# Transformer layer: mLSTM and convolution mixing, product-key experts, gated embedding projection

A Trainium2 kernel in raw Bass, and a series of changes to it. Each change is traced through the code, then its result is given.

SP streams `w_in`, `w_out`, `wq` and `w_gate` in quarters through the four `raw` slots; the scalar engine rounds each half into `w_hi`, Pool forms the remainder in `w_lo`, and the tensor engine multiplies both parts into PSUM. In the expert stage the slots go in groups of four: the vector engine copies index lists from `expert`, Pool gathers U and V rows by indirect DMA, the vector engine forms dot products, the scalar engine applies Gelu, and the tensor engine adds the V rows scaled by `v_diag`. Group g's `dot_products` run ahead of group g - 1's `diagonals`, with `par` choosing one of two buffers. The engines are ordered by counting semaphores, several of which hold a starting count, such as the G that `pe.sem_inc(v_used, G)` adds. The sum is then normalised, transposed and multiplied with `w_gate`, and `pT` is multiplied with `w_proj`, for the last gated addition.

## The inputs

The reference program's inputs, by name, type and shape:

~~~text
x: float32 [1, 256, 2048]
p: float32 [1, 1, 256, 256]
norm_mix_g: float32 [1, 2048]
w_in: float32 [1, 2048, 7176]
conv_w: float32 [1, 3, 1024]
mlstm_gate_b: float32 [1, 8]
mlstm_norm_g: float32 [1, 1024]
w_out: float32 [1, 2048, 2048]
norm_ffn_g: float32 [1, 2048]
peer_wq: float32 [1, 2048, 2048]
peer_keys: float32 [1, 8, 2, 128, 128]
peer_u: float32 [1, 16384, 2048]
peer_v: float32 [1, 16384, 2048]
norm_ple_g: float32 [1, 2048]
ple_w_gate: float32 [1, 2048, 2048]
ple_w_proj: float32 [1, 256, 2048]
norm_final_g: float32 [2048]
~~~

## The kernel

This version passes the check below. Parts that the changes do not touch are left out, as marked.

~~~python
from contextlib import ExitStack
import concourse.bass as bass
from concourse import mybir
F32 = mybir.dt.float32
F32R = mybir.dt.float32r
U32 = mybir.dt.uint32
ALU = mybir.AluOpType
ACT = mybir.ActivationFunctionType
AX = mybir.AxisListType
P = 128
D = 2048
S = 256
TT = S // P
KT = D // P
KQ = KT // 4
NB = 512
ROUND = 2 * NB
CONV = 1024
TAPS = 3
H, HD = 4, 256
HW = HD + 1
CT = CONV // P
PH, TOPK, NK = 8, 16, 128
CAND = TOPK * TOPK
SLOTS = PH * TOPK
PLE = 256
PT = PLE // P
EPS = 1e-6
FAR = -3.0e38
G = 4
GROUPS = SLOTS // G
RING = 4
KH = KQ // 2
HALVES = 2
SPLIT = 4
EARLY = 4
UNITS = TT * PH - EARLY
UNIT_STEPS = 29
Q_AT, B_AT, GATES_AT = 3072, 0, 7168
BLOCKS_OUT, BLOCKS_WQ, BLOCKS_PLE = 4, 4, 4
class Count:
    def __init__(self, engine, sem):
        self.engine, self.sem, self.n, self.steps = engine, sem, 0, 0
    def done(self, instruction):
        instruction.then_inc(self.sem, 1)
        self.n, self.steps = self.n + 1, self.steps + 1
    def wait(self):
        self.engine.wait_ge(self.sem, self.n)
    def wait_apart(self, passed):
        self.wait()
        self.engine.sem_inc(passed, 1)
def build(nc, x, p, g_mix, w_in, conv_w, gate_b, g_mlstm, w_out, g_ffn, wq, keys, u_tab, v_tab,
          g_ple, w_gate, w_proj, g_final, out):
    ctx = ExitStack()
    with ctx:
        def sb(name, shape, dt=F32):
            return ctx.enter_context(nc.sbuf_tensor(name, shape, dt))
        def sem(name):
            return ctx.enter_context(nc.semaphore(name))
# ... lines 60 to 68 left out
        def view(size, pattern, **sizes):
            v = big[:, at[0]:at[0] + size].rearrange(pattern, **sizes)
            at[0] += size
            return v
# ... lines 73 to 117 left out
        gb = sb("gb", [P, 2 * H])
        eps = sb("eps", [P, 1])
        sq_part = sb("sq_part", [P, TT, 4])
        sq_sum = sb("sq_sum", [P, TT])
        root = sb("root", [P, TT])
        rstd = sb("rstd", [P, TT])
        gates = sb("gates", [P, TT, 2 * H])
        abs_f = sb("abs_f", [P, TT, H])
        exp_f = sb("exp_f", [P, TT, H])
        log_f = sb("log_f", [P, TT, H])
        lf = sb("lf", [P, TT, H])
        bcum = sb("bcum", [P, TT, H])
        e_in = sb("e_in", [P, TT, H])
# ... lines 131 to 162 left out
        ps = [ctx.enter_context(nc.psum_tensor(f"ps{i}", [P, NB], F32)) for i in range(8)]
# ... lines 164 to 219 left out
        idx_u_ready = sem("idx_u_ready")
        idx_v_ready = sem("idx_v_ready")
        gate_c = sem("gate_c")
        u_in = [sem(f"u_in{i}") for i in range(G)]
        v_in = [sem(f"v_in{i}") for i in range(G)]
        u_used = sem("u_used")
        v_used = sem("v_used")
        act_ready = sem("act_ready")
        diag_ready = sem("diag_ready")
        peer_out = sem("peer_out")
        ple_mm = sem("ple_mm")
        sig_out = sem("sig_out")
        ple_used = sem("ple_used")
        ple_added = sem("ple_added")
        out_ready = sem("out_ready")
        stored = [sem(f"stored{t}") for t in range(TT)]
        act_c = sem("act_c")
        dve_c = sem("dve_c")
        pool_c = sem("pool_c")
        passed_v, passed_p, passed_s = sem("passed_v"), sem("passed_p"), sem("passed_s")
        OUT0, WQ0, PLE0 = 14, 18, 22
        Y_STEPS = (0, 2, 1, 3)
        ORDER_IN, ORDER_OUT = (0, 1, 2, 3), (2, 3, 0, 1)
        def through(n):
            return SPLIT + HALVES * RING * (n + 1)
        def tr_bank(norm, s):
            return ps[4 * (s // 4) + s % 4] if norm == 2 else ps[4 + s % 4]
        block = ctx.enter_context(nc.Block())
        @block.sync
        def _(sp):
            sp.dma_start(h[:, 0, :], x[0:P, :]).then_inc(x_in[0], 16)
            sp.dma_start(g_rows, g_mix.to_broadcast([P, D])).then_inc(gain_in[0], 16)
            sp.dma_start(h[:, 1, :], x[P:2 * P, :]).then_inc(x_in[1], 16)
            def load(slot, n, src, quarter, col):
                sp.wait_ge(lo_ready, n * HALVES + HALVES)
                sp.sem_inc(passed_s, 1)
                sp.dma_start(raw[slot], src.rearrange("(k p) n -> p k n", p=P)
                             [:, quarter * KQ:(quarter + 1) * KQ, bass.ds(col, NB)]).then_inc(raw_in[slot], 16)
            def stream(src, at, blocks, block0, order=ORDER_IN):
                with sp.Fori(0, blocks) as i:
                    for j, quarter in enumerate(order):
                        load(j, i * RING + (block0 * RING + j), src, quarter, i * NB + at)
            stream(w_in, Q_AT, 8, 0)
            stream(w_in, B_AT, 6, 8)
            stream(w_out, 0, BLOCKS_OUT, OUT0, ORDER_OUT)
            sp.wait_ge(conv_v, 2)
            sp.dma_start(g_rows, g_ffn.to_broadcast([P, D])).then_inc(gain_in[1], 16)
            stream(wq, 0, BLOCKS_WQ, WQ0)
            for j in range(2):
                load(j, PLE0 * RING + j, w_gate, j, 0)
            sp.wait_ge(now_used, UNITS + 1)
            sp.dma_start(ple_rows, g_ple.to_broadcast([P, D])).then_inc(gain_in[2], 16)
            sp.wait_ge(v_used, G + TT * SLOTS)
            sp.dma_start(wp, w_proj.rearrange("(k p) n -> p k n", p=P)).then_inc(wp_in, 16)
            for j in range(2, RING):
                load(j, PLE0 * RING + j, w_gate, j, 0)
            sp.dma_start(g_rows, g_final.to_broadcast([P, D])).then_inc(final_in, 16)
            stream(w_gate, NB, BLOCKS_PLE - 1, PLE0 + 1)
            for t in range(TT):
                for n, half in enumerate((slice(0, D // 2), slice(D // 2, D))):
                    sp.wait_ge(out_ready, 2 * t + n + 1)
                    sp.dma_start(out[t * P:(t + 1) * P, half], xn[:, t, half]).then_inc(stored[t], 16)
            for t in range(TT):
                sp.wait_ge(stored[t], 2 * 16)
        @block.gpsimd
        def _(pool):
            step = Count(pool, pool_c)
            step.done(pool.memset(ident[:, :], 0.0))
            step.done(pool.memset(ones[:, :], 1.0))
            step.done(pool.memset(mask[:, :], 0.0))
            step.done(pool.memset(eps[:, :], EPS))
            step.done(pool.memset(vS[:, :, :, HD:HW], 1.0))
            step.done(pool.memset(expert[:, TT * SLOTS:TT * SLOTS + 2 * G], 0))
            step.wait()
            pool.affine_select(out=ident[:, :], in_=ident[:, :], compare_op=ALU.not_equal, fill=1.0,
                               base=0, pattern=[[-1, P]], channel_multiplier=1).then_inc(consts, 1)
            pool.affine_select(out=tri, in_=ones[:, :], compare_op=ALU.is_ge, fill=0.0,
                               base=0, pattern=[[1, P]], channel_multiplier=-1).then_inc(consts, 1)
            pool.affine_select(out=mask[:, :], in_=mask[:, :], compare_op=ALU.is_ge, fill=FAR,
                               base=0, pattern=[[-1, P]], channel_multiplier=1).then_inc(consts, 1)
            pool.affine_select(out=last_row, in_=ones[:, :], compare_op=ALU.is_ge, fill=0.0,
                               base=-(P - 1), pattern=[[0, P]], channel_multiplier=1).then_inc(consts, 1)
            pool.iota(iota16[:, :], pattern=[[1, TOPK]], base=0, channel_multiplier=0,
                      allow_small_or_imprecise_dtypes=True).then_inc(consts, 1)
            def make_lo(n, slot):
                for part in range(HALVES):
                    buffer = (HALVES * slot + part) % SPLIT
                    pool.wait_ge(hi_ready, n * HALVES + (part + 1))
                    pool.tensor_tensor(w_lo[buffer][:, :, :], raw[slot][:, part * KH:(part + 1) * KH, :],
                                       w_hi[buffer][:, :, :].bitcast(F32), ALU.subtract).then_inc(lo_ready, 1)
            def gather_u(par, g):
                pool.wait_ge(idx_u_ready, g + 1)
                pool.wait_ge(u_used, g * G + G)
                pool.sem_inc(passed_p, 1)
                for s in range(G):
                    pool.indirect_dma_start(
                        out=u_rows[s], out_offset=None, in_=u_tab[:, :],
                        in_offset=bass.IndirectOffsetOnAxis(ap=idx_u[par][:, s:s + 1], axis=0),
                    ).then_inc(u_in[s], 16)
            def gather_v(par, g):
                pool.wait_ge(idx_v_ready, g + 1)
                for s in range(G):
                    pool.wait_ge(v_used, g * G + (s + 1))
                    pool.sem_inc(passed_p, 1)
                    pool.indirect_dma_start(
                        out=v_rows[s], out_offset=None, in_=v_tab[:, :],
                        in_offset=bass.IndirectOffsetOnAxis(ap=idx_v[par][:, s:s + 1], axis=0),
                    ).then_inc(v_in[s], 16)
            with pool.Fori(0, PLE0 - 1) as i:
                for j in range(RING):
# ... lines 330 to 334 left out
            for j in range(2):
                make_lo(PLE0 * RING + j, j)
            pool.wait_ge(lo_ready, HALVES * RING * (PLE0 + 1))
            gather_v(0, 0)
            with pool.Fori(1, TT * GROUPS // 2) as i:
# ... lines 340 to 349 left out
        def _(pe):
# ... lines 351 to 359 left out
            def transpose_norm(norm, tiles=(0, 1)):
                for t in tiles:
                    for q in range(4):
                        if q % 2 == 0:
                            pe.wait_ge(xn_ready, (norm * TT + t) * 2 + q // 2 + 1)
                        s = 4 * t + q
                        if t and norm != 2:
                            pe.wait_ge(xT_v, norm * 8 + s - 3)
                        for j in range(4):
                            last = nc.tensor.transpose(tr_bank(norm, s)[:, j * P:(j + 1) * P],
                                                       xn[:, t, (4 * q + j) * P:(4 * q + j + 1) * P], ident[:, :])
                        last.then_inc(tr_mm, 1)
            def wait_half(i, block0, half):
                pe.wait_ge(lo_ready, i * (HALVES * RING) + (HALVES * RING * (block0 + 1) + half + 1))
            def channel_block(b, i, block0, halves=(0, HALVES * RING)):
                for j in range(*halves):
                    wait_half(i, block0, j)
                    hi, lo = w_hi[j % SPLIT], w_lo[j % SPLIT]
                    for c in range(4):
                        out_c = ps[2 * b + c // 2][:, c % 2 * S:(c % 2 + 1) * S]
                        for k in range(KH):
                            kk = j * KH + k
                            nc.tensor.matmul(out_c, lo[:, k, c * P:(c + 1) * P], xT_hi[:, kk, :],
                                             start=(kk == 0 and c % 2 == 0), stop=False)
                            nc.tensor.matmul(out_c, hi[:, k, c * P:(c + 1) * P], xT_lo[:, kk, :],
                                             start=False, stop=False)
                            last = nc.tensor.matmul(out_c, hi[:, k, c * P:(c + 1) * P], xT_hi[:, kk, :],
                                                    start=False, stop=(kk == KT - 1 and c % 2 == 1))
                    last.then_inc(half_used, 1)
            def token_block(b, i, block0, order=ORDER_IN):
                for j in range(HALVES * RING):
                    quarter = order[j // HALVES]
                    wait_half(i, block0, j)
                    if order == ORDER_OUT and j % HALVES == 0:
                        if quarter >= 2:
                            pe.wait_ge(yT_v, 2 * (quarter - 1))
                        else:
                            pe.wait_ge(conv_v, quarter + 1)
                    hi, lo = w_hi[j % SPLIT], w_lo[j % SPLIT]
                    for t in range(TT):
                        for k in range(KH):
                            kk = quarter * KQ + j % HALVES * KH + k
                            nc.tensor.matmul(ps[2 * b + t][:, :], xT_lo[:, kk, t * P:(t + 1) * P], hi[:, k, :],
                                             start=(j == 0 and k == 0), stop=False)
                            nc.tensor.matmul(ps[2 * b + t][:, :], xT_hi[:, kk, t * P:(t + 1) * P], lo[:, k, :],
                                             start=False, stop=False)
                            last = nc.tensor.matmul(ps[2 * b + t][:, :], xT_hi[:, kk, t * P:(t + 1) * P], hi[:, k, :],
                                                    start=False, stop=(j == HALVES * RING - 1 and k == KH - 1))
                    last.then_inc(half_used, 1)
# ... lines 409 to 417 left out
            rows = TAPS * CT
            nc.tensor.transpose(ps[5][:, 0:rows], stack[:, :], ident[0:rows, 0:rows]).then_inc(setup_mm, 1)
            pe.wait_ge(small_in[4], 16)
            for t in range(TT):
# ... lines 422 to 443 left out
            nc.tensor.matmul(ps[4][:, 384:392], tri, lf[:, :, :].rearrange("p a h -> p (a h)"),
                             start=True, stop=True).then_inc(setup_mm, 1)
            pe.wait_ge(free_v, 4 + 8)
            for a in range(TT):
# ... lines 448 to 459 left out
            last.then_inc(mix_mm, 1)
            def tokens(first, last):
                with pe.Fori(first, last) as i:
                    for b in range(2):
                        pe.wait_ge(free_v, i * 4 + (2 * b + 10))
                        token_block(b, i * 2, 4 + b)
            tokens(0, 1)
            pe.wait_ge(mb_ready, 1)
            nc.tensor.matmul(ps[4][:, 0:2 * H], last_row, mb[:, :], start=True, stop=True).then_inc(mix_mm, 1)
            tokens(1, 2)
            pe.wait_ge(m_ready, 1)
# ... lines 471 to 483 left out
            for n in range(2 * H):
                if n >= 4:
                    pe.wait_ge(bank_a, n - 3)
                nc.tensor.matmul(ps[(4 + n) % 8][:, 0:HW], kN[:, n // 2, n % 2 * P:(n % 2 + 1) * P],
                                 vS[:, 0, n // 2, :], start=True, stop=True).then_inc(bank_mm, 1)
            for hh in range(H):
                if hh % 2 == 0:
# ... lines 491 to 502 left out
            pe.wait_ge(bank_v, 8)
            def rounds(first, last):
                with pe.Fori(first, last) as i:
                    for b in range(2):
                        pe.wait_ge(free_v, i * 4 + (2 * b + 18))
                        channel_block(b, i * 2, 8 + b)
# ... lines 509 to 523 left out
            def scores(b, i):
                pe.wait_ge(q_out, i * 4 + (2 * b + 2))
                pe.wait_ge(scores_out, i * 2 + (b + 1))
                for t in range(TT):
                    for c in range(4):
                        last = nc.tensor.matmul(
                            ps[4 + 2 * b + t][:, c * P:(c + 1) * P], q_heads[b][:, c, t * P:(t + 1) * P],
                            keysT[:, bass.ds(i * 8 + (4 * b + c), 1), :].rearrange("p a n -> p (a n)"),
                            start=(c == 0), stop=(c == 3))
                last.then_inc(scores_mm, 1)
            with pe.Fori(0, 2) as i:
                channel_block(0, i * 2, WQ0)
                channel_block(1, i * 2, WQ0 + 1, (0, HALVES))
                scores(0, i)
                channel_block(1, i * 2, WQ0 + 1, (HALVES, HALVES * RING))
                scores(1, i)
            pe.wait_ge(scores_mm, BLOCKS_WQ)
            pe.sem_inc(v_used, G)
            def add_rows(t, first, last):
                with pe.Fori(first, last) as i:
                    for par in range(2):
                        g = i * 2 + par
                        for s in range(G):
                            pe.wait_ge(v_in[s], g * 16 + 16)
                            pe.wait_ge(diag_ready, g * G + (s + 1))
                            for n in range(4):
                                last_mm = nc.tensor.matmul(ps[4 * t + n][:, :], v_diag[s],
                                                           v_rows[s][:, n * NB:(n + 1) * NB],
                                                           start=False, stop=True, skip_group_check=True)
                            last_mm.then_inc(v_used, 1)
            pe.wait_ge(scores_out, 6)
            for t in range(TT):
                for n in range(4):
                    nc.tensor.matmul(ps[4 * t + n][:, :], ident[:, :], h[:, t, n * NB:(n + 1) * NB],
                                     start=True, stop=True)
                if t == 0:
                    add_rows(0, 0, GROUPS // 2)
                else:
                    add_rows(1, GROUPS // 2, GROUPS // 2 + 1)
                    transpose_norm(2, (0,))
                    add_rows(1, GROUPS // 2 + 1, GROUPS)
            transpose_norm(2, (1,))
            pe.wait_ge(xT_v, 3 * 8)
            with pe.Fori(0, 2) as i:
                for b in range(2):
                    pe.wait_ge(ple_used, i * 4 + (2 * b + 2))
                    pe.wait_ge(wp_in, 16)
                    for t in range(TT):
                        for k in range(PT):
                            last = nc.tensor.matmul(ps[4 + 2 * b + t][:, :], pT[:, k, t * P:(t + 1) * P],
                                                    wp[:, k, bass.ds(i * ROUND + b * NB, NB)],
                                                    start=(k == 0), stop=(k == PT - 1))
                    last.then_inc(ple_mm, 1)
                    pe.wait_ge(sig_out, i * 4 + (2 * b + 2))
                    token_block(b, i * 2, PLE0 + b)
        @block.scalar
        def _(act):
            step = Count(act, act_c)
            act.dma_start(gw, w_in[:, GATES_AT:GATES_AT + 2 * H].rearrange("(k p) n -> p k n", p=P))\
                .then_inc(small_in[0], 16)
            act.dma_start(gb[:, :], gate_b.to_broadcast([P, 2 * H])).then_inc(small_in[1], 16)
# ... lines 585 to 589 left out
            def square(t):
                step.done(nc.scalar.activation(xn[:, t, :], h[:, t, :], ACT.Square, accum_out=sq_sum[:, t:t + 1]))
                step.wait()
            def square_part(t, n):
                part = slice(n * NB, (n + 1) * NB)
                nc.scalar.activation(xn[:, t, part], h[:, t, part], ACT.Square,
                                     accum_out=sq_part[:, t, n:n + 1]).then_inc(sq_parts, 1)
            def square_blocks(n):
                for t in range(TT):
                    square_part(t, n)
            def mean_root(t, norm):
                if norm:
                    act.wait_ge(sum_ready, (norm - 1) * TT + t + 1)
                nc.scalar.activation(root[:, t:t + 1], sq_sum[:, t:t + 1], ACT.Sqrt, bias=eps[:, :],
                                     scale=1.0 / D).then_inc(sq_done, 1)
            def transposes_hi(norm, steps=range(8)):
                for s in steps:
                    act.wait_ge(tr_mm, norm * 8 + s + 1)
                    nc.scalar.activation(xT_hi[:, s % 4 * 4:s % 4 * 4 + 4, s // 4 * P:(s // 4 + 1) * P],
                                         tr_bank(norm, s)[:, :].rearrange("p (k t) -> p k t", k=4), ACT.Copy)\
                        .then_inc(xT_a, 1)
            def make_hi(turn, n, slot):
                act.wait_ge(raw_in[slot], turn * 16 + 16)
                for part in range(HALVES):
                    act.wait_ge(half_used, n * HALVES + (part + 1))
                    nc.scalar.activation(w_hi[(HALVES * slot + part) % SPLIT][:, :, :],
                                         raw[slot][:, part * KH:(part + 1) * KH, :], ACT.Copy).then_inc(hi_ready, 1)
            def hi_quarters(first, last):
                for n in range(first, last):
                    make_hi(n // RING, n, n % RING)
            def hi_blocks(first, last):
                with act.Fori(first, last) as i:
                    for j in range(RING):
                        make_hi(i, i * RING + j, j)
# ... lines 624 to 627 left out
            act.wait_ge(small_in[0], 16)
            nc.scalar.activation(gw_split[:, :, 0, :], gw, ACT.Copy).then_inc(gw_a, 1)
            transposes_hi(0)
            hi_quarters(0, 2)
# ... lines 632 to 634 left out
            nc.scalar.activation(log_f[:, :, :], exp_f[:, :, :], ACT.Ln, bias=1.0).then_inc(softplus, 1)
            hi_quarters(2, RING)
            hi_blocks(1, 6)
            hi_quarters(6 * RING, 6 * RING + 2)
            act.wait_ge(m_ready, 1)
            for a in range(TT):
                for hh in range(H):
                    nc.scalar.activation(pw[:, a * H + hh, :], pw[:, a * H + hh, :], ACT.Exp,
                                         bias=neg_m[:, a, hh:hh + 1])
            nc.scalar.activation(decay[:, :, :], decay[:, :, :], ACT.Exp)
            nc.scalar.activation(floor[:, :, :], neg_m[:, :, :], ACT.Exp).then_inc(pw_ready, 1)
            hi_quarters(6 * RING + 2, 7 * RING)
            hi_blocks(7, 8)
            hi_quarters(8 * RING, 8 * RING + 2)
            act.wait_ge(free_v, 4 + 16)
            nc.scalar.activation(o_sig, o_sig, ACT.Sigmoid).then_inc(o_out, 1)
            for hh in range(H):
                act.wait_ge(bank_mm, hh + 1)
                nc.scalar.activation(num[:, 0, hh, :], ps[hh][:, 0:HW], ACT.Copy).then_inc(bank_a, 1)
            for hh in range(H):
                act.wait_ge(bank_mm, 4 + 2 * hh + 1)
                nc.scalar.activation(state[:, hh, 0, :], ps[(4 + 2 * hh) % 8][:, 0:HW], ACT.Copy).then_inc(bank_a, 1)
            for hh in range(H):
                act.wait_ge(bank_mm, 12 + hh + 1)
                nc.scalar.activation(num[:, 1, hh, :], ps[4 + hh][:, 0:HW], ACT.Copy).then_inc(bank_a, 1)
            act.wait_ge(rden_ready, 1)
            for a in range(TT):
# ... lines 662 to 670 left out
            act.wait_ge(conv_ready, 1)
            nc.scalar.activation(xT_hi[:, 0:4, :], conv[:, 0:4, :], ACT.Copy).then_inc(conv_a, 1)
            hi_quarters(OUT0 * RING, OUT0 * RING + 1)
            act.wait_ge(half_used, through(OUT0 - 1))
            for n, s in enumerate(Y_STEPS):
                act.wait_ge(yT_mm, n + 1)
                c = CT + s % 2 * 4
                nc.scalar.activation(xT_hi[:, c:c + 4, s // 2 * P:(s // 2 + 1) * P],
                                     ps[4 + s][:, :].rearrange("p (k t) -> p k t", k=4), ACT.Copy).then_inc(yT_a, 1)
            hi_quarters(OUT0 * RING + 1, OUT0 * RING + 2)
            act.wait_ge(conv_ready, 2)
            nc.scalar.activation(xT_hi[:, 4:8, :], conv[:, 4:8, :], ACT.Copy).then_inc(conv_a, 1)
            for n in range(BLOCKS_OUT):
                at_n = (OUT0 + n) * RING + 2
# ... lines 685 to 690 left out
            def queries(m):
                if m >= 2:
                    act.wait_ge(scores_mm, m - 1)
                act.wait_ge(half_used, through(WQ0 + m))
                for j in range(2):
                    nc.scalar.activation(q_heads[m % 2][:, 2 * j:2 * j + 2, :].rearrange("p c t -> p (c t)"),
                                         ps[2 * (m % 2) + j][:, :], ACT.Copy).then_inc(q_out, 1)
            def scores(m):
                act.wait_ge(scores_mm, m + 1)
                nc.scalar.activation((scores1[:, 4 * m - 8:4 * m - 4, :] if m >= 2 else scores0[:, m, :, :])
                                     .rearrange("p c n -> p (c n)"), ps[4 + 2 * (m % 2)][:, :], ACT.Copy)
                nc.scalar.activation(scores1[:, 4 * m + 8:4 * m + 12, :].rearrange("p c n -> p (c n)"),
                                     ps[5 + 2 * (m % 2)][:, :], ACT.Copy).then_inc(scores_out, 1)
            def gates_of(first, heads):
                act.wait_ge(below_ready, 2 if first else 1)
                nc.scalar.activation(gate[:, first * TOPK:(first + heads) * TOPK], below_top[:, 0:heads * TOPK],
                                     ACT.Exp).then_inc(gate_exp, 1)
            q0 = WQ0 * RING
            for m in (0, 2):
                at_m = q0 + RING * m + 2
                hi_quarters(at_m, at_m + RING)
                queries(m)
                hi_quarters(at_m + RING, at_m + RING + 1)
                scores(m)
                if m == 2:
                    gates_of(0, EARLY)
                hi_quarters(at_m + RING + 1, at_m + 2 * RING)
                queries(m + 1)
                scores(m + 1)
            def group(par, g):
                act.wait_ge(u_used, g * G + 2 * G)
                nc.scalar.activation(act_now[par][:, :], dots[par][:, :], ACT.Gelu).then_inc(act_ready, 1)
            def groups(first, last):
                with act.Fori(first, last) as i:
                    for par in range(2):
                        group(par, i * 2 + par)
            def sums_squared(t):
                for n in range(4):
                    act.wait_ge(peer_out, 4 * t + n + 1)
                    square_part(t, n)
                mean_root(t, 2)
            act.wait_ge(scores_out, 2 + BLOCKS_WQ)
            group(0, 0)
            group(1, 1)
            with act.Fori(0, UNITS // 2) as i:
                for par in range(2):
                    act.wait_ge(now_used, i * 2 + (par + 1))
                    nc.scalar.activation(scores_now[:, :, :], scores1[:, bass.ds(i * 4 + 2 * par, 2), :],
                                         ACT.Copy).then_inc(now_ready, 1)
                    group(par, i * 2 + (par + 2))
            gates_of(EARLY, UNITS)
            groups(1 + UNITS // 2, GROUPS // 2 + 1)
            sums_squared(0)
            groups(GROUPS // 2 + 1, GROUPS // 2 + 2)
            transposes_hi(2, range(4))
            groups(GROUPS // 2 + 2, GROUPS)
            sums_squared(1)
            transposes_hi(2, range(4, 8))
            def last_gate(m):
                act.wait_ge(half_used, through(PLE0 + m))
                if m >= 2:
                    act.wait_ge(ple_added, 2 * (m - 1))
                for t in range(TT):
                    nc.scalar.activation(sig[m % 2][t], ps[2 * (m % 2) + t][:, :], ACT.Sigmoid).then_inc(sig_out, 1)
            q0 = PLE0 * RING
            hi_quarters(q0 + 2, q0 + RING + 2)
            for m in range(BLOCKS_PLE):
                last_gate(m)
# ... lines 759 to 764 left out
        def _(dve):
            step = Count(dve, dve_c)
            v = nc.vector
            def normalise(norm, tiles=(0, 1)):
                if norm:
                    for t in tiles:
                        if norm == 2:
                            dve.wait_ge(sq_parts, 2 * TT * 2 + 4 * (t + 1))
                        else:
                            dve.wait_ge(sq_parts, (norm - 1) * TT * 4 + 6 + t + 1)
                        v.tensor_reduce(sq_sum[:, t:t + 1], sq_part[:, t, :], axis=AX.X, op=ALU.add)\
                            .then_inc(sum_ready, 1)
                gain = ple_rows if norm == 2 else g_rows
                for t in tiles:
                    dve.wait_ge(sq_done, norm * TT + t + 1)
                    step.done(v.reciprocal(rstd[:, t:t + 1], root[:, t:t + 1]))
                    step.wait()
                    if t == 0:
                        dve.wait_ge(final_in if norm == 3 else gain_in[norm], 16)
                    for half in (slice(0, D // 2), slice(D // 2, D)):
                        v.scalar_tensor_tensor(out=xn[:, t, half], in0=h[:, t, half], scalar=rstd[:, t:t + 1],
                                               in1=gain[:, half], op0=ALU.mult, op1=ALU.mult)\
                            .then_inc(out_ready if norm == 3 else xn_ready, 1)
            def transposes_lo(norm, steps=range(8)):
                for s in steps:
                    dve.wait_ge(xT_a, norm * 8 + s + 1)
                    to = slice(s % 4 * 4, s % 4 * 4 + 4), slice(s // 4 * P, (s // 4 + 1) * P)
                    v.tensor_tensor(xT_lo[:, to[0], to[1]], tr_bank(norm, s)[:, :].rearrange("p (k t) -> p k t", k=4),
                                    xT_hi[:, to[0], to[1]].bitcast(F32), ALU.subtract).then_inc(xT_v, 1)
            def empty_channels(dst, n, scale=None):
                b = n % 2
                dve.wait_ge(half_used, through(n))
                for j in range(2):
                    to = dst[:, 4 * b + 2 * j:4 * b + 2 * j + 2, :].rearrange("p c t -> p (c t)")
                    if scale is None:
                        v.tensor_copy(to, ps[2 * b + j][:, :]).then_inc(free_v, 1)
                    else:
                        v.tensor_scalar(to, ps[2 * b + j][:, :], scale, None, ALU.mult).then_inc(free_v, 1)
# ... lines 803 to 926 left out
            for n in range(12, 14):
                b = n % 2
                dve.wait_ge(half_used, through(n))
                if b == 1:
                    for m, s in enumerate(Y_STEPS):
                        dve.wait_ge(yT_a, m + 1)
                        c, to = CT + s % 2 * 4, slice(s // 2 * P, (s // 2 + 1) * P)
                        v.tensor_tensor(xT_lo[:, c:c + 4, to], ps[4 + s][:, :].rearrange("p (k t) -> p k t", k=4),
                                        xT_hi[:, c:c + 4, to].bitcast(F32), ALU.subtract).then_inc(yT_v, 1)
                for j in range(2):
                    zz = zT[:, 4 * b + 2 * j:4 * b + 2 * j + 2, :].rearrange("p c t -> p (c t)")
# ... lines 938 to 966 left out
            def top16(lists):
                for part in (slice(0, 8), slice(8, 16)):
                    for s, _, src in lists:
                        step.done(v.max(s[:, part], src))
                    step.wait_apart(passed_v)
                    for s, n, src in lists:
                        step.done(v.max_index(n[:, part], s[:, part], src))
                    step.wait_apart(passed_v)
                    if part.start == 0:
                        for s, _, src in lists:
                            step.done(v.match_replace(src, s[:, part], src, FAR))
                        step.wait_apart(passed_v)
            def top_experts(heads, source, cand, hot, to):
                n = heads
                top16([(top_s[:, a, e, :], top_i[:, a, e, :], source(a, e)) for a in range(n) for e in range(2)])
# ... lines 982 to 1010 left out
                step.wait_apart(passed_v)
            def softmax(first, heads):
                wide = [P, heads, TOPK]
                per_head = gate[:, first * TOPK:(first + heads) * TOPK].rearrange("p (n k) -> p n k", k=TOPK)
                sums, inv = gate_sum[:, first:first + heads], gate_inv[:, first:first + heads]
                v.tensor_tensor(below_top[:, 0:heads * TOPK].rearrange("p (n k) -> p n k", k=TOPK), per_head,
                                per_head[:, :, 0:1].to_broadcast(wide), ALU.subtract).then_inc(below_ready, 1)
                dve.wait_ge(gate_exp, 2 if first else 1)
                step.done(v.tensor_reduce(sums, per_head, axis=AX.X, op=ALU.add))
                step.wait()
                step.done(v.reciprocal(inv, sums))
                step.wait()
                step.done(v.tensor_tensor(per_head, per_head, inv.unsqueeze(2).to_broadcast(wide), ALU.mult))
                step.wait()
            dve.wait_ge(consts, 5)
            dve.wait_ge(pool_c, 6)
            for m in range(EARLY // 2):
                dve.wait_ge(scores_out, 2 + (m + 1))
                dve.sem_inc(passed_v, 1)
                top_experts(2, lambda a, e: scores0[:, m, 2 * a + e, :],
                            tmp[:, 0:2 * CAND].rearrange("p (h c) -> p h c", h=2),
                            tmp[:, 2 * CAND:4 * CAND].rearrange("p (h k a) -> p h k a", h=2, k=TOPK),
                            2 * m * TOPK)
                if m < 2:
                    v.tensor_copy(idx_u[m][:, :], expert[:, m * G:(m + 1) * G]).then_inc(idx_u_ready, 1)
            softmax(0, EARLY)
            def dot_products(t, par, g):
                if not isinstance(g, int) or g > 0:
                    dve.wait_ge(v_used, g * G)
                v.tensor_copy(idx_v[par][:, :], expert[:, bass.ds(g * G, G)]).then_inc(idx_v_ready, 1)
                for s in range(G):
                    dve.wait_ge(u_in[s], g * 16 + 16)
                    v.tensor_tensor_reduce(out=u_rows[s], in0=u_rows[s], in1=xn[:, t, :], scale=1.0,
                                           scalar=0.0, op0=ALU.mult, op1=ALU.add,
                                           accum_out=dots[par][:, s:s + 1]).then_inc(u_used, 1)
                v.tensor_copy(idx_u[par][:, :], expert[:, bass.ds(g * G + 2 * G, G)]).then_inc(idx_u_ready, 1)
            def diagonals(par, g):
                v.tensor_copy(gate_now[par][:, :], gate[:, bass.ds(g * G, G)]).then_inc(gate_c, 1)
                dve.wait_ge(act_ready, g + 1)
                dve.wait_ge(gate_c, g + 1)
                for s in range(G):
                    dve.wait_ge(v_used, g * G + (s + 1))
                    v.tensor_scalar(v_diag[s], ident[:, :], act_now[par][:, s:s + 1],
                                    gate_now[par][:, s:s + 1], ALU.mult, ALU.mult).then_inc(diag_ready, 1)
            def groups(t, first, last):
                with dve.Fori(first, last) as i:
                    for par in range(2):
                        dot_products(t, par, i * 2 + par)
                        diagonals(1 - par, i * 2 + (par - 1))
            def sum_and_normalise(t):
                dve.wait_ge(v_used, G + (t + 1) * SLOTS)
                for n in range(4):
                    v.tensor_copy(h[:, t, n * NB:(n + 1) * NB], ps[4 * t + n][:, :]).then_inc(peer_out, 1)
                dve.wait_ge(peer_out, 4 * (t + 1))
                normalise(2, (t,))
            dot_products(0, 0, 0)
            dot_products(0, 1, 1)
            diagonals(0, 0)
            base, first = step.n, step.steps
            with dve.Fori(0, UNITS // 2) as i:
                for par in range(2):
                    dot_products(0, par, i * 2 + (par + 2))
                    diagonals(1 - par, i * 2 + (par + 1))
                    step.n = i * (2 * UNIT_STEPS) + (base + par * UNIT_STEPS)
                    dve.wait_ge(now_ready, i * 2 + (par + 1))
                    dve.sem_inc(passed_v, 1)
                    top_experts(1, lambda a, e: scores_now[:, e, :],
                                tmp[:, 512:512 + CAND].rearrange("p (h c) -> p h c", h=1),
                                tmp[:, 768:768 + CAND].rearrange("p (h k a) -> p h k a", h=1, k=TOPK),
                                i * (2 * TOPK) + (EARLY + par) * TOPK)
                    dve.sem_inc(now_used, 1)
            assert step.steps - first == 2 * UNIT_STEPS, step.steps - first
            step.n = base + UNITS * UNIT_STEPS
            softmax(EARLY, UNITS)
            groups(0, 1 + UNITS // 2, GROUPS // 2)
            groups(1, GROUPS // 2, GROUPS // 2 + 1)
# ... lines 1087 to 1093 left out
            for n in range(BLOCKS_PLE):
                b = n % 2
                dve.wait_ge(ple_mm, n + 1)
                dve.wait_ge(sig_out, 4 + 2 * (n + 1))
                for t in range(TT):
                    v.tensor_tensor(sig[b][t], ps[4 + 2 * b + t][:, :], sig[b][t], ALU.mult).then_inc(ple_used, 1)
# ... lines 1100 to 1104 left out
_VIEWS = {
# ... lines 1106 to 1110 left out
def kernel(**inputs):
# ... lines 1112 to 1117 left out
    for name, shape in _VIEWS.items():
        a = _np.ascontiguousarray(inputs[name]).reshape(shape)
        arrays[f"in_{name}"] = a
        args.append(nc.dram_tensor(f"in_{name}", shape, _mybir.dt.from_np(a.dtype), kind="ExternalInput").ap())
    args.append(nc.dram_tensor("out_h", (S, D), F32, kind="ExternalOutput").ap())
# ... lines 1123 to 1126 left out
~~~

## The check

Each version is built for the chip and then run in the instruction-level simulator with its race detector on. The run must end, and the outputs must be finite and agree with the reference within bounds. A version can fail by a data race (a PSUM bank conflict among them), a semaphore race, a deadlock, NaN or inf, wrong values, a read of memory that it has not written, or a refusal by the build. The simulator fills memory that was never written with NaN and refuses most reads of bytes that still belong to an earlier tile.

## Change 1, to the kernel above

~~~diff
--- before.py
+++ after.py
@@ -1031,19 +1031,17 @@
                             tmp[:, 0:2 * CAND].rearrange("p (h c) -> p h c", h=2),
                             tmp[:, 2 * CAND:4 * CAND].rearrange("p (h k a) -> p h k a", h=2, k=TOPK),
                             2 * m * TOPK)
-                if m < 2:
-                    v.tensor_copy(idx_u[m][:, :], expert[:, m * G:(m + 1) * G]).then_inc(idx_u_ready, 1)
+                v.tensor_copy(idx_u[m][:, :], expert[:, m * G:(m + 1) * G]).then_inc(idx_u_ready, 1)
             softmax(0, EARLY)
             def dot_products(t, par, g):
-                if not isinstance(g, int) or g > 0:
-                    dve.wait_ge(v_used, g * G)
-                v.tensor_copy(idx_v[par][:, :], expert[:, bass.ds(g * G, G)]).then_inc(idx_v_ready, 1)
                 for s in range(G):
                     dve.wait_ge(u_in[s], g * 16 + 16)
                     v.tensor_tensor_reduce(out=u_rows[s], in0=u_rows[s], in1=xn[:, t, :], scale=1.0,
                                            scalar=0.0, op0=ALU.mult, op1=ALU.add,
                                            accum_out=dots[par][:, s:s + 1]).then_inc(u_used, 1)
                 v.tensor_copy(idx_u[par][:, :], expert[:, bass.ds(g * G + 2 * G, G)]).then_inc(idx_u_ready, 1)
+            def v_list(par, g):
+                v.tensor_copy(idx_v[par][:, :], expert[:, bass.ds(g * G, G)]).then_inc(idx_v_ready, 1)
             def diagonals(par, g):
                 v.tensor_copy(gate_now[par][:, :], gate[:, bass.ds(g * G, G)]).then_inc(gate_c, 1)
                 dve.wait_ge(act_ready, g + 1)
@@ -1057,6 +1055,7 @@
                     for par in range(2):
                         dot_products(t, par, i * 2 + par)
                         diagonals(1 - par, i * 2 + (par - 1))
+                        v_list(par, i * 2 + par)
             def sum_and_normalise(t):
                 dve.wait_ge(v_used, G + (t + 1) * SLOTS)
                 for n in range(4):
@@ -1064,13 +1063,16 @@
                 dve.wait_ge(peer_out, 4 * (t + 1))
                 normalise(2, (t,))
             dot_products(0, 0, 0)
+            v_list(0, 0)
             dot_products(0, 1, 1)
             diagonals(0, 0)
+            v_list(1, 1)
             base, first = step.n, step.steps
             with dve.Fori(0, UNITS // 2) as i:
                 for par in range(2):
                     dot_products(0, par, i * 2 + (par + 2))
                     diagonals(1 - par, i * 2 + (par + 1))
+                    v_list(par, i * 2 + (par + 2))
                     step.n = i * (2 * UNIT_STEPS) + (base + par * UNIT_STEPS)
                     dve.wait_ge(now_ready, i * 2 + (par + 1))
                     dve.sem_inc(passed_v, 1)
~~~

The copy of `expert` into `idx_v[par]` moves from the head of `dot_products` into `v_list`, called after `diagonals` (for group 0 after `dot_products`) without its own `v_used` wait, and the always-true `m < 2` test goes. Two things are to be checked: whether the `v_used` waits in `diagonals` order each `idx_v[par]` overwrite behind the `gather_v` that last read it, and whether the later `idx_v_ready` leaves no cycle of waits with Pool.

`v_list(par, g)` overwrites the list that `gather_v` of group g - 2 read. It follows `diagonals` of g - 1, whose last slot waits `v_used >= 4g`. `pe.sem_inc(v_used, G)` supplies 4 and each group 4 more, so 4g means that groups 0 to g - 2 are added. PE adds a slot only after its `v_in[s]` wait, so those gathers have ended. For g = 2 the wait is 8: group 0 is done. The dropped wait asked for the same 4g.

For g >= 1, `gather_v` of g also waits `v_used >= 4g + 1`, slot 0 of group g - 1, which needs `diagonals` of g - 1. DVE runs that after `dot_products` of g, so in the passing kernel `gather_u` of g already precedes `gather_v` of g on Pool. The rest of that `diagonals` needs nothing above 4g.

Groups 1 and 2 have their V gathers in the first trip of `pool.Fori(1, TT * GROUPS // 2)`, two groups a trip, so group 2's U gather must come no later than that trip; with two U groups a trip, group 0's cannot lie in the loop and comes ahead of `gather_v(0, 0)`. Each list still adds one count, and no circle forms.

Verdict: it passes the check.

Result: the version passed the check.

## Change 2, to the kernel above

~~~diff
--- before.py
+++ after.py
@@ -1044,6 +1044,8 @@
                                            scalar=0.0, op0=ALU.mult, op1=ALU.add,
                                            accum_out=dots[par][:, s:s + 1]).then_inc(u_used, 1)
                 v.tensor_copy(idx_u[par][:, :], expert[:, bass.ds(g * G + 2 * G, G)]).then_inc(idx_u_ready, 1)
+            def v_list(par, g):
+                v.tensor_copy(idx_v[par][:, :], expert[:, bass.ds(g * G, G)]).then_inc(idx_v_ready, 1)
             def diagonals(par, g):
                 v.tensor_copy(gate_now[par][:, :], gate[:, bass.ds(g * G, G)]).then_inc(gate_c, 1)
                 dve.wait_ge(act_ready, g + 1)
@@ -1057,6 +1059,7 @@
                     for par in range(2):
                         dot_products(t, par, i * 2 + par)
                         diagonals(1 - par, i * 2 + (par - 1))
+                        v_list(par, i * 2 + par)
             def sum_and_normalise(t):
                 dve.wait_ge(v_used, G + (t + 1) * SLOTS)
                 for n in range(4):
@@ -1064,13 +1067,16 @@
                 dve.wait_ge(peer_out, 4 * (t + 1))
                 normalise(2, (t,))
             dot_products(0, 0, 0)
+            v_list(0, 0)
             dot_products(0, 1, 1)
             diagonals(0, 0)
+            v_list(1, 1)
             base, first = step.n, step.steps
             with dve.Fori(0, UNITS // 2) as i:
                 for par in range(2):
                     dot_products(0, par, i * 2 + (par + 2))
                     diagonals(1 - par, i * 2 + (par + 1))
+                    v_list(par, i * 2 + (par + 2))
                     step.n = i * (2 * UNIT_STEPS) + (base + par * UNIT_STEPS)
                     dve.wait_ge(now_ready, i * 2 + (par + 1))
                     dve.sem_inc(passed_v, 1)
~~~

A new `v_list`, called after the first two groups, in the unit loop and in `groups`, copies `expert` into `idx_v[par]`, while `dot_products` keeps its own copy. Two things are to be checked: whether `idx_v_ready` at `g + 1` still means that the list of group `g` is written, and whether no write of `idx_v[par]` can meet a `gather_v` that is still reading it.

`dot_products(0, 0, 0)` copies the list into `idx_v[0]` and brings `idx_v_ready` to 1; `v_list(0, 0)` copies it again and brings the count to 2. `gather_v(1, 1)` waits `idx_v_ready >= 2`, yet `idx_v[1]` is still unwritten then. The count runs two a group, so `g + 1` no longer names group g's list.

Between the two copies DVE waits `u_in[s] >= 16` four times, runs the dot products and copies `idx_u[0]`. Those rows come from `gather_u`, which waits on `idx_u_ready` and `u_used`, neither of which the first copy raises. `v_list` has no wait of its own. The Trainium skill's page "VectorE: DVE Perf Modes" says that the drain between two instructions is no visibility fence, so issue order settles nothing.

The second write of `idx_v[0]` is therefore unordered against the first. It is met first, because the wrong count exists only through that copy's own increment. Both copies store the same four columns, so this pair alone would leave a chip the same bytes; the detector's rule is broken.

Verdict: it fails with a data race.

Result: the version failed with a data race.

~~~text
RaceCondition: Single-core race (core 0)
WRITE(idx_v0) without proper synchronization with prior op WRITE(idx_v0) which is DVE instruction #264, but this WRITE is only synchronized with DVE instructions through #263.
Prior Instruction I-5383 : DVE TensorCopy wait:S[dve_c]>=145 out=[dt.uint32@idx_v0_set:[[4, 128], [1, 4]]] in=[dt.uint32@expert_set:[[264, 128], [1, 4]]]  update:S[idx_v_ready]++1
Current Instruction I-5393 : DVE TensorCopy out=[dt.uint32@idx_v0_set:[[4, 128], [1, 4]]] in=[dt.uint32@expert_set:[[264, 128], [1, 4]]]  update:S[idx_v_ready]++1
~~~

## Change 3, to the kernel above

~~~diff
--- before.py
+++ after.py
@@ -643,8 +643,7 @@
                                          bias=neg_m[:, a, hh:hh + 1])
             nc.scalar.activation(decay[:, :, :], decay[:, :, :], ACT.Exp)
             nc.scalar.activation(floor[:, :, :], neg_m[:, :, :], ACT.Exp).then_inc(pw_ready, 1)
-            hi_quarters(6 * RING + 2, 7 * RING)
-            hi_blocks(7, 8)
+            hi_blocks(5, 8)
             hi_quarters(8 * RING, 8 * RING + 2)
             act.wait_ge(free_v, 4 + 16)
             nc.scalar.activation(o_sig, o_sig, ACT.Sigmoid).then_inc(o_out, 1)
@@ -701,10 +700,6 @@
                                      .rearrange("p c n -> p (c n)"), ps[4 + 2 * (m % 2)][:, :], ACT.Copy)
                 nc.scalar.activation(scores1[:, 4 * m + 8:4 * m + 12, :].rearrange("p c n -> p (c n)"),
                                      ps[5 + 2 * (m % 2)][:, :], ACT.Copy).then_inc(scores_out, 1)
-            def gates_of(first, heads):
-                act.wait_ge(below_ready, 2 if first else 1)
-                nc.scalar.activation(gate[:, first * TOPK:(first + heads) * TOPK], below_top[:, 0:heads * TOPK],
-                                     ACT.Exp).then_inc(gate_exp, 1)
             q0 = WQ0 * RING
             for m in (0, 2):
                 at_m = q0 + RING * m + 2
@@ -712,11 +707,13 @@
                 queries(m)
                 hi_quarters(at_m + RING, at_m + RING + 1)
                 scores(m)
-                if m == 2:
-                    gates_of(0, EARLY)
                 hi_quarters(at_m + RING + 1, at_m + 2 * RING)
                 queries(m + 1)
                 scores(m + 1)
+            def gates_of(first, heads):
+                act.wait_ge(below_ready, 2 if first else 1)
+                nc.scalar.activation(gate[:, first * TOPK:(first + heads) * TOPK], below_top[:, 0:heads * TOPK],
+                                     ACT.Exp).then_inc(gate_exp, 1)
             def group(par, g):
                 act.wait_ge(u_used, g * G + 2 * G)
                 nc.scalar.activation(act_now[par][:, :], dots[par][:, :], ACT.Gelu).then_inc(act_ready, 1)
~~~

On the scalar engine, `hi_blocks(5, 8)` replaces `hi_quarters(6 * RING + 2, 7 * RING)` and `hi_blocks(7, 8)`, `gates_of` is defined later, and the call `gates_of(0, EARLY)` is removed. Two things are to be checked: whether each quarter is split into `w_hi` once, with `hi_ready` counting accordingly, and whether `gate_exp` reaches the value that `softmax(0, EARLY)` awaits.

`hi_blocks(1, 6)` splits quarters 4 to 23 and `hi_quarters(6 * RING, 6 * RING + 2)` splits 24 and 25. `hi_blocks(5, 8)` then takes blocks 5, 6 and 7, quarters 20 to 31, so 20 to 25 are split twice and `hi_ready` runs 12 counts ahead of its quarters.

The first repeat is `make_hi(5, 20, 0)`. It waits `raw_in[0] >= 96`; ACT's strongest earlier wait on that semaphore is 112, for quarter 24. SP's load of quarter 28 goes into the same `raw[0]` and waits only `lo_ready >= 58`, which the splits up to quarter 24 supply; it raises `raw_in[0]` to 128. Nothing holds that load behind the repeated read, and the read does not wait for 128. The activation reads `raw[0]` while quarter 28 may be landing there, a race, and on a chip `w_hi[0]` gets wrong data.

With `gates_of(0, EARLY)` gone, `gate_exp` stays 0: `softmax(0, EARLY)` waits for 1, and ACT's `group(0, 0)` waits `u_used >= 8` from the dot products behind that softmax. That deadlock lies after the query blocks, so the race on `raw[0]` is met first.

Verdict: it fails with a data race.

Result: the version failed with a data race.

~~~text
RaceCondition: Single-core race (core 0)
READ(raw0) without proper synchronization with prior op WRITE(raw0) that updates raw_in0 to 128, but this READ only waited on raw_in0 >= 112. The prior op is SDMA packets on HWDGE queue of SP (qSPDynamicHW) engines 0,1,2,3,4,5,6,7,8,9,10,11,12,13,14,15 (#31 on engine 0).
Prior Instruction I-74 :  SP DMACopy out=[dt.float32@raw0_set:[[2048, 128], [512, 4], [1, 512]], R64[SP_bcreg0_lo:SP_bcreg0_hi]] in=[dt.float32@in_w_in_set:R[SP_tmp_72][[7176, 128], [918528, 4], [1, 512]], R64[SP_bcreg0_lo:SP_bcreg0_hi]] queue=qSPDynamicHW mode=Copy oob_is_err=True cce_op=AluOpType.bypass single_packet=False ant_dge_precooked=True  update:S[raw_in0]+=16
[cut]
~~~
